# Reworked start-up of the first normalisation: load order, gain broadcast through the PE, statistics on GpSimd, and scratch and warm-up placement

A Trainium2 kernel in raw Bass, reviewed for correctness before it was run.

## The reference

~~~python
import jax, jax.numpy as jnp
from jax import lax
import numpy as np
D_MODEL = 1024
BATCH = 1
SEQ = 512
DEPTH = 2
HEAD_DIM = 64
D_CONV = 512
D_LRU = 512
N_CONV_GROUPS = D_CONV // HEAD_DIM
N_LRU_HEADS = D_LRU // HEAD_DIM
D_MIX = D_CONV + D_LRU
D_IN = 3 * D_CONV + 2 * D_LRU
CONV_A_WIDTH = 3
CONV_B_WIDTH = 4
LRU_C = 8.0
D_FF = 3072
N_EXPERTS = 8
TOP_K = 2
D_FF_EXPERT = 3584
MOE_BLOCK = 128
N_DENSE = (DEPTH + 1) // 2
N_MOE = DEPTH // 2
EPS = 1e-6
kernel_name = "hymba_conv_rglru_moe_trunk"
def rms_norm(x, g):
    x32 = x.astype(jnp.float32)
    y = x32 * lax.rsqrt(jnp.mean(x32 * x32, axis=-1, keepdims=True) + EPS)
    return (y * g.astype(jnp.float32)).astype(x.dtype)
def group_rms_norm(x, g, group):
    b, s, d = x.shape
    xg = x.astype(jnp.float32).reshape(b, s, d // group, group)
    xg = xg * lax.rsqrt(jnp.mean(xg * xg, axis=-1, keepdims=True) + EPS)
    return (xg.reshape(b, s, d) * g.astype(jnp.float32)).astype(x.dtype)
def causal_depthwise_conv(u, w, bias):
    k, c = w.shape
    y = lax.conv_general_dilated(
        u, w[:, None, :].astype(u.dtype), window_strides=(1,), padding=[(k - 1, 0)],
        dimension_numbers=("NWC", "WIO", "NWC"), feature_group_count=c)
    return y + bias.astype(u.dtype)
def rg_lru(x, w_r, b_r, w_i, b_i, lam):
    b, s, d = x.shape
    x32 = x.astype(jnp.float32)
    xh = x32.reshape(b, s, N_LRU_HEADS, HEAD_DIM)
    r = jax.nn.sigmoid(jnp.einsum("bshd,hde->bshe", xh, w_r.astype(jnp.float32)).reshape(b, s, d)
                       + b_r.astype(jnp.float32))
    i = jax.nn.sigmoid(jnp.einsum("bshd,hde->bshe", xh, w_i.astype(jnp.float32)).reshape(b, s, d)
                       + b_i.astype(jnp.float32))
    log_a = -LRU_C * r * jax.nn.softplus(-lam.astype(jnp.float32))
    a = jnp.exp(log_a)
    u = jnp.sqrt(-jnp.expm1(2.0 * log_a)) * (i * x32)
    def combine(left, right):
        a1, b1 = left
        a2, b2 = right
        return a1 * a2, a2 * b1 + b2
    _, h = lax.associative_scan(combine, (a, u), axis=1)
    return h.astype(x.dtype)
def hybrid_mixer(xn, w_in, conv_a_w, conv_a_b, conv_b_w, conv_b_b,
                 w_r, b_r, w_i, b_i, lam, g_mix, w_out):
    z = jnp.einsum("bsd,de->bse", xn, w_in)
    xa, gb, gc, xr, gr = jnp.split(
        z, [D_CONV, 2 * D_CONV, 3 * D_CONV, 3 * D_CONV + D_LRU], axis=-1)
    ya = gb * causal_depthwise_conv(gc * xa, conv_a_w, conv_a_b)
    yr = rg_lru(causal_depthwise_conv(xr, conv_b_w, conv_b_b), w_r, b_r, w_i, b_i, lam) * jax.nn.gelu(gr)
    y = jnp.concatenate([ya, yr], axis=-1)
    y = group_rms_norm(y, g_mix, HEAD_DIM)
    return jnp.einsum("bse,ed->bsd", y, w_out)
def swiglu(x, w1, w3, w2):
    h = jax.nn.silu(jnp.einsum("bsd,df->bsf", x, w1)) * jnp.einsum("bsd,df->bsf", x, w3)
    return jnp.einsum("bsf,fd->bsd", h, w2)
def moe_swiglu(x, w_router, w1, w3, w2):
    b, s, d = x.shape
    t = b * s
    xf = x.reshape(t, d)
    logits = jnp.einsum("td,de->te", xf.astype(jnp.float32), w_router.astype(jnp.float32))
    top_vals, top_idx = lax.top_k(logits, TOP_K)
    gates = jax.nn.softmax(top_vals, axis=-1)
    n_assign = t * TOP_K
    expert_ids = top_idx.reshape(-1).astype(jnp.int32)
    token_ids = jnp.arange(n_assign, dtype=jnp.int32) // TOP_K
    gate_flat = gates.reshape(-1)
    order = jnp.argsort(expert_ids)
    sorted_e = expert_ids[order]
    counts = jnp.bincount(expert_ids, length=N_EXPERTS)
    padded = (counts + MOE_BLOCK - 1) // MOE_BLOCK * MOE_BLOCK
    start = jnp.cumsum(counts) - counts
    pad_end = jnp.cumsum(padded)
    pad_start = pad_end - padded
    rank = jnp.arange(n_assign, dtype=jnp.int32) - start[sorted_e]
    dest = pad_start[sorted_e] + rank
    n_blocks = -(-n_assign // MOE_BLOCK) + N_EXPERTS
    cap = n_blocks * MOE_BLOCK
    buf_tok = jnp.zeros((cap,), jnp.int32).at[dest].set(token_ids[order])
    buf_gate = jnp.zeros((cap,), jnp.float32).at[dest].set(gate_flat[order])
    block_start = jnp.arange(n_blocks, dtype=jnp.int32) * MOE_BLOCK
    block_expert = jnp.minimum(jnp.searchsorted(pad_end, block_start, side="right"), N_EXPERTS - 1)
    xb = xf[buf_tok].reshape(n_blocks, MOE_BLOCK, d)
    def expert_block(args):
        xblk, e = args
        h = jax.nn.silu(xblk @ w1[e]) * (xblk @ w3[e])
        return h @ w2[e]
    yb = lax.map(expert_block, (xb, block_expert)).reshape(cap, d)
    yb = yb * buf_gate[:, None].astype(yb.dtype)
    out = jnp.zeros((t, d), x.dtype).at[buf_tok].add(yb.astype(x.dtype))
    return out.reshape(b, s, d)
def setup_inputs(seed: int = 0) -> dict:
    key = jax.random.key(seed)
    ks = jax.random.split(key, 24)
    f32 = jnp.float32
    def nrm(k, shape, fan_in):
        return jax.random.normal(k, shape, f32) * (fan_in ** -0.5)
    def gain(k, shape):
        return 1.0 + 0.05 * jax.random.normal(k, shape, f32)
    def small(k, shape):
        return 0.02 * jax.random.normal(k, shape, f32)
    u = jax.random.uniform(ks[10], (DEPTH, D_LRU), f32, 0.9, 0.999)
    s_root = u ** (1.0 / LRU_C)
    lam = jnp.log(s_root) - jnp.log1p(-s_root)
    return {
        "x": jax.random.normal(ks[0], (BATCH, SEQ, D_MODEL), f32),
        "norm_mix_g": gain(ks[1], (DEPTH, D_MODEL)),
        "w_in": nrm(ks[2], (DEPTH, D_MODEL, D_IN), D_MODEL),
        "conv_a_w": nrm(ks[3], (DEPTH, CONV_A_WIDTH, D_CONV), CONV_A_WIDTH),
        "conv_a_b": small(ks[4], (DEPTH, D_CONV)),
        "conv_b_w": nrm(ks[5], (DEPTH, CONV_B_WIDTH, D_LRU), CONV_B_WIDTH),
        "conv_b_b": small(ks[6], (DEPTH, D_LRU)),
        "lru_w_r": nrm(ks[7], (DEPTH, N_LRU_HEADS, HEAD_DIM, HEAD_DIM), HEAD_DIM),
        "lru_b_r": small(ks[8], (DEPTH, D_LRU)),
        "lru_w_i": nrm(ks[9], (DEPTH, N_LRU_HEADS, HEAD_DIM, HEAD_DIM), HEAD_DIM),
        "lru_b_i": small(ks[11], (DEPTH, D_LRU)),
        "lru_lambda": lam,
        "mix_out_g": gain(ks[12], (DEPTH, D_MIX)),
        "w_out": nrm(ks[13], (DEPTH, D_MIX, D_MODEL), D_MIX),
        "norm_ffn_g": gain(ks[14], (DEPTH, D_MODEL)),
        "ffn_w1": nrm(ks[15], (N_DENSE, D_MODEL, D_FF), D_MODEL),
        "ffn_w3": nrm(ks[16], (N_DENSE, D_MODEL, D_FF), D_MODEL),
        "ffn_w2": nrm(ks[17], (N_DENSE, D_FF, D_MODEL), D_FF),
        "router_w": nrm(ks[18], (N_MOE, D_MODEL, N_EXPERTS), D_MODEL),
        "expert_w1": nrm(ks[19], (N_MOE, N_EXPERTS, D_MODEL, D_FF_EXPERT), D_MODEL),
        "expert_w3": nrm(ks[20], (N_MOE, N_EXPERTS, D_MODEL, D_FF_EXPERT), D_MODEL),
        "expert_w2": nrm(ks[21], (N_MOE, N_EXPERTS, D_FF_EXPERT, D_MODEL), D_FF_EXPERT),
        "final_g": gain(ks[22], (D_MODEL,)),
    }
def reference(x, norm_mix_g, w_in, conv_a_w, conv_a_b, conv_b_w, conv_b_b,
              lru_w_r, lru_b_r, lru_w_i, lru_b_i, lru_lambda, mix_out_g, w_out,
              norm_ffn_g, ffn_w1, ffn_w3, ffn_w2, router_w, expert_w1, expert_w3,
              expert_w2, final_g):
    h = x
    for layer in range(DEPTH):
        hn = rms_norm(h, norm_mix_g[layer])
        h = h + hybrid_mixer(hn, w_in[layer], conv_a_w[layer], conv_a_b[layer],
                             conv_b_w[layer], conv_b_b[layer], lru_w_r[layer], lru_b_r[layer],
                             lru_w_i[layer], lru_b_i[layer], lru_lambda[layer],
                             mix_out_g[layer], w_out[layer])
        hn = rms_norm(h, norm_ffn_g[layer])
        j = layer // 2
        if layer % 2 == 0:
            h = h + swiglu(hn, ffn_w1[j], ffn_w3[j], ffn_w2[j])
        else:
            h = h + moe_swiglu(hn, router_w[j], expert_w1[j], expert_w3[j], expert_w2[j])
    return rms_norm(h, final_g)
_drawn_inputs = setup_inputs
def setup_inputs(seed=0):
    import zlib
    import numpy as np
    out = dict(_drawn_inputs(seed))
    spreads = {}
    factors = {'lru_b_r': 4.31, 'lru_b_i': 5.647}
    for name, (base, spread) in spreads.items():
        noise = np.random.default_rng([zlib.crc32(name.encode()), seed]).standard_normal(out[name].shape)
        drawn = base * np.exp(spread * noise) if base else spread * noise
        out[name] = __import__('jax').numpy.asarray(drawn.astype(out[name].dtype))
    for name, factor in factors.items():
        out[name] = (out[name] * factor).astype(out[name].dtype)
    return out
~~~

## The kernel before

This version passed the check below.

Parts that the change does not touch are left out, as marked.

~~~python
from contextlib import ExitStack
import concourse.bass as bass
from concourse import mybir
P = 128
F32 = mybir.dt.float32
F32R = mybir.dt.float32r
U32 = mybir.dt.uint32
I32 = mybir.dt.int32
ALU = mybir.AluOpType
ACT = mybir.ActivationFunctionType
AX = mybir.AxisListType.X
D = 1024
T = 512
KD = D // P
TB = T // P
LAYERS = 2
DC = 512
JT = DC // P
E = 8
EPS = 1e-6
RAW, CONV = 3, 6
UNIT = 2048
MIX_UNITS = 14
SECTIONS = (3, 4, 2, 0, 1)
OUT_ORDER = (0, 2, 3, 1)
FFN_G, MOE_G = 3072 // 256, 3584 // 256
HALF = T // 2
WIN = 176
EXT = WIN - P
MID = 152
WIDE = "wide"
GROUP = 512
GROUPS = 3584 // GROUP
UNITS = 6 * GROUPS
LEAD = 5
MORE = (2 * T - 1) // WIN
DEEP = (T - 1) // WIN
VIS = E + MORE
F0 = 2
FFN_BASE = MIX_UNITS
MIX1_BASE = FFN_BASE + 2 * 3 * FFN_G
MOE_BASE = MIX1_BASE + MIX_UNITS
MOE_F = F0 + 2 * 2 * FFN_G
BIG = 3.0e38
assert EXT <= P // 2
assert UNITS % CONV == 0 and CONV % RAW == 0 and CONV == 6
C_CAW, C_CAB, C_CBW, C_CBB, C_BR, C_BI, C_LAM, C_MG, C_END = 0, 24, 32, 64, 72, 80, 88, 96, 112
C_HBR, C_HBI, C_SP2 = 0, 8, 16
def build_program(nc, x, norm_mix_g, w_in, conv_a_w, conv_a_b, conv_b_w, conv_b_b, lru_w_r, lru_b_r,
                  lru_w_i, lru_b_i, lru_lambda, mix_out_g, w_out, norm_ffn_g, ffn_w1, ffn_w3, ffn_w2,
                  router_w, expert_w1, expert_w3, expert_w2, final_g, out):
    with ExitStack() as ctx:
        def sb(name, shape, dt):
            return ctx.enter_context(nc.sbuf_tensor(name, shape, dt))
        def sem(name):
            return ctx.enter_context(nc.semaphore(name))
# ... lines 57 to 59 left out
        XN = sb("XN", [P, 2, KD, T], F32R)
        RES = sb("RES", [P, TB, D], F32)
        OV = sb("OV", [P, 8192], F32)
# ... lines 63 to 69 left out
        RW = sb("RW", [P, KD, 2 * E], F32R)
        SM = sb("SM", [P, 64], F32)
# ... lines 72 to 80 left out
        PS = ctx.enter_context(nc.psum_tensor("PS", [P, 8, 512], F32))
        mhalf, eps1, tiny, warm = (small[:, i:i + 1] for i in range(4))
        Y = OV[:, 0:4096].rearrange("p (t n) -> p t n", t=KD)
# ... lines 84 to 86 left out
        BD = OV[:, 7168:8192].rearrange("p (g j n) -> p g j n", g=2, j=JT)
# ... lines 88 to 93 left out
        XF = XN.rearrange("p a k n -> p (a k n)")
        XX = XF[:, 0:2 * KD * WIN].rearrange("p (a k n) -> p a k n", a=2, k=KD)
# ... lines 96 to 122 left out
        pos = OV[:, 6912:6952]
        lamw = OV[:, 6656:6784]
        LT = OV[:, 5632:6144]
        S0 = OV[:, 4608:4608 + TB * WIN].rearrange("p (b n) -> p b n", b=TB)
        slots, tokf = OV[:, 5376:5376 + WIN], OV[:, 5568:5568 + TB]
        praw = OV[:, 6784:6848].rearrange("p (k e) -> p k e", k=KD)
        e_T = PS[:, 3, :].rearrange("p (c h n) -> p h c n", h=2, n=P // 2)[:, :, :, 0:EXT]
        e_X = XX.rearrange("p a (h c) n -> p a h c n", h=2)[:, :, :, :, P:WIN]
        x_tok = nc.dram_tensor("x_tok", [T, D], F32)
        x_half = x_tok[:, :].rearrange("t (h n) -> (t h) n", h=2)
        y_rows = nc.dram_tensor("y_rows", [VIS * WIN, D], F32)
        l_rows = nc.dram_tensor("l_rows", [WIN * VIS, 1], U32)
        names = """near_sel near_pos last_wout last_add last_ss last_xt last_T last_hi last_lo small_ok x0 x1 x2 x3 raw00 raw01 raw10 raw11 raw20 raw21 prm_in bd_in gB0_in gB_in gF_in rw_in
          const_ok bd_zero step prm_T prm_ok lam_exp sp_ok rw_hi rw_ok warm_up
          ss_done mean_done rs_done xt_done xT_done xhi_done xlo_done x_stored
          hi_done lo_done z_done xc_ready gr_used gc_used xa_used gate_done tr_done ti_done T_done S_done
          yout_done sq_done stat_done rt_done yn_done yhi_done ylo_done wout_done res_done
          w1_done w3_done w2_done c1_done s1_done sl_done c3_done s3_done hm_done hh_done hl_done
          hid_zero unit_used up_half a_free h_done T_ready hid_hi hid_ok w1_low w1_sum w1_silu w3_low w3_sum
          y_part y_evac gath_in gext_in gT_done ghi_done glo_done y_stored
          log_done log_sb log_T first_sel first_list gd_ok gate_exp sel_ok pos_done addr_ok list_zero zero_out list_out lists_in idx_ok turns sizes_ok table_ok
          fin0 fin1 fin2 fin3 fin_acc fin_ready out_done map_ok y_ext y_top ty_hi ty_lo t_done last_acc small_up map_step const_col add_half map_part iota_ok gate7_ok""".split()
        s = {n: sem(n) for n in names}
        def lanes(v):
            return v.rearrange("(k p) n -> p k n", p=P)
# ... lines 148 to 151 left out
        base_of = (0, MIX1_BASE)
        def x_home(n):
            q, b = n // TB, n % TB
            if q == 0:
                return x4[:, b, :]
            return xa[:, b, :] if q == 2 and b < 2 else xt[:, b % 2, :]
        def x_banks(n):
            b = n % 2
# ... lines 160 to 168 left out
        Y_TILES = ((4, 5, 0, 1), (6, 7, 2, 3))
        OUT_TILES = (0, 1, 4, 5, 6, 7, 2, 3)
# ... lines 171 to 214 left out
                visit(n_more + (E - 1), c)
            with eng.Else():
                visit(n_more + (E - 1), None)
        block = ctx.enter_context(nc.Block())
        @block.sync
        def _(sp):
            def load(u0, du, src, parts):
                for h in range(2):
                    if not (isinstance(du, int) and u0 + du < RAW):
                        sp.wait_ge(s["lo_done"], du * 2 + (2 * (u0 - RAW) + h + 1))
                    sp.dma_start(raw[:, u0 % RAW, half(h)].rearrange("p (a b) -> p a b", a=parts // 2),
                                 src[:, h * parts // 2:(h + 1) * parts // 2, :]).then_inc(s[f"raw{u0 % RAW}{h}"], 16)
            for b in range(TB):
                sp.dma_start(RES[:, b, :], x[0, b * P:(b + 1) * P, :]).then_inc(s[f"x{b}"], 16)
                if b == 1:
                    sp.dma_start(gB, norm_mix_g[0].partition_broadcast(P)).then_inc(s["gB0_in"], 16)
            def mixer_units(l):
                for i in range(10):
                    if l == 0 and i == 2:
                        for v, c in rows:
                            sp.dma_start(prow[c:c + v.shape[0], :], v).then_inc(s["prm_in"], 16)
                        sp.dma_start(praw, router_w[0].rearrange("(k p) e -> p k e", p=P)).then_inc(s["rw_in"], 16)
                    c = SECTIONS[i % 5] * DC + (i // 5) * 256
                    load(base_of[l] + i, 0, win_v[l][:, :, c:c + 256], KD)
                for i, o in enumerate(OUT_ORDER):
                    load(base_of[l] + 10 + i, 0, wout_v[l][:, 2 * o:2 * o + 2, :], 2)
            def group(u0, du, g, a1, a3, a2):
                load(u0, du, a1(bass.ds(g * 256, 256)), KD)
                load(u0 + 1, du, a3(bass.ds(g * 256, 256)), KD)
                load(u0 + 2, du, a2(bass.ds(g * 2, 2)), 2)
            def expert(i, e):
# ... lines 246 to 256 left out
                up_units(e3_v, 2, 0, i * UNITS)
                with sp.Fori(1, GROUPS) as g:
                    up_units(e1_v, -2, g, i * UNITS + g * 6)
                    up_units(e3_v, 0, g, i * UNITS + g * 6)
# ... lines 261 to 263 left out
            with sp.Fori(0, 2) as h:
                with sp.Fori(0, FFN_G) as g:
                    group(FFN_BASE, h * (3 * FFN_G) + g * 3, g, lambda c: w1_v[:, :, c], lambda c: w3_v[:, :, c],
                          lambda k: w2_v[:, k, :])
            mixer_units(1)
            with sp.Fori(0, E - 1) as v:
                expert(v, v)
            sp.wait_ge(s["table_ok"], 1)
            n_more = sp.value_load(table[0:1, 7:8], min_val=0, max_val=MORE)
            with sp.If(n_more > 0):
                with sp.Fori(0, MORE) as j:
                    with sp.If(j < n_more):
                        expert(j + (E - 1), sp.value_load(table[0:1, bass.ds(j, 1)], min_val=0, max_val=E - 1))
                    with sp.Else():
                        sp.nop()
            with sp.Else():
                sp.nop()
            expert(n_more + (E - 1), E - 1)
            for b in range(TB):
                for h in range(1 if b < TB - 1 else 2):
                    sp.wait_ge(s["fin_ready"], b + 1 + h)
                    c = slice(512 * h, 512 * h + 512) if b == TB - 1 else slice(0, D)
                    sp.dma_start(out[0, b * P:(b + 1) * P, c], RES[:, b, c]).then_inc(s["out_done"], 16)
            sp.wait_ge(s["out_done"], 16 * (TB + 1))
        @block.scalar
        def _(act):
            act.wait_ge(s["small_ok"], 3)
            act.activation(warm, mhalf, ACT.Square).then_inc(s["warm_up"], 1)
            for n in ("c1_done", "sl_done", "c3_done", "hh_done"):
                act.sem_inc(s[n], F0)
            act.sem_inc(s["a_free"], 1)
            def split(u0, du, q, halves=(0, 1)):
                r = u0 % RAW
                for h in halves:
                    act.wait_ge(s[f"raw{r}{h}"], q * 16 + 16 * (u0 // RAW + 1))
                    act.activation(whi[:, u0 % CONV, half(h)], raw[:, r, half(h)],
                                   ACT.Copy).then_inc(s["hi_done"], 1)
            def mix_split(l, i):
                mix_gate(act, l, i)
                split(base_of[l] + i, 0, 0)
            def squares(n, scratch):
                if n >= 2:
                    act.wait_ge(s["ss_done"], n - 1)
                act.activation(scratch, RES[:, n % TB, :], ACT.Square,
                               accum_out=SM[:, n:n + 1]).then_inc(s["ss_done"], 1)
            def last_squares():
                n = 4 * TB - 1
                scratch = junk[:, 1, :]
                act.wait_ge(s["ss_done"], n)
                act.activation(scratch[:, 0:512], RES[:, TB - 1, 0:512], ACT.Square,
                               accum_out=SM[:, n:n + 1]).then_inc(s["last_ss"], 1)
                act.wait_ge(s["res_done"], 2 * TB)
                act.activation(scratch[:, 512:1024], RES[:, TB - 1, 512:1024], ACT.Square,
                               accum_out=SM[:, 60:61]).then_inc(s["ss_done"], 1)
            def x_hi(n):
                b = n % TB
                if n == 4 * TB - 1:
                    for h in range(2):
                        if h:
                            act.wait_ge(s["xT_done"], n + 1)
                        else:
                            act.wait_ge(s["last_T"], 1)
                        act.activation(XN[:, 0, 4 * h:4 * h + 4, b * P:(b + 1) * P],
                                       PS[:, 6 + h, :].rearrange("p (k n) -> p k n", n=P),
                                       ACT.Copy).then_inc(s["xhi_done" if h else "last_hi"], 1)
                    return
                act.wait_ge(s["xT_done"], n + 1)
                src = PS[:, x_banks(n), :].rearrange("p a (k n) -> p (a k) n", n=P)
                act.activation(XN[:, 0, :, b * P:(b + 1) * P], src, ACT.Copy).then_inc(s["xhi_done"], 1)
            def start_norm():
                for b in range(TB):
                    act.wait_ge(s[f"x{b}"], 16)
                    squares(b, PS[:, 2 * (b % 2):2 * (b % 2) + 2, :].rearrange("p a n -> p (a n)"))
                for h in range(2):
                    x_hi(h)
                    split(0, 0, 0, (h,))
                split(1, 0, 0)
                x_hi(2)
                x_hi(3)
            def second_norm():
                x_hi(2 * TB)
                x_hi(2 * TB + 1)
                for b in (2, 3):
                    act.wait_ge(s["y_evac"], b + 1)
                    squares(2 * TB + b, junk[:, b % 2, :])
                x_hi(2 * TB + 2)
                x_hi(2 * TB + 3)
            def norm(q, ready):
                for b in range(TB):
                    if q == 3 and b == TB - 1:
                        act.wait_ge(s["last_add"], 1)
                        last_squares()
                        x_hi(q * TB + 2)
                        continue
                    act.wait_ge(*ready(b))
                    squares(q * TB + b, junk[:, b % 2, :])
                    for n in ((), (), (0, 1), (2,))[b]:
                        x_hi(q * TB + n)
                if q == 1:
                    act.wait_ge(s["wout_done"], TB)
                    split(FFN_BASE + 2, 0, 0)
                    act.activation(warm, mhalf, ACT.Silu).then_inc(s["warm_up"], 1)
                x_hi(q * TB + TB - 1)
# ... lines 367 to 382 left out
            def pair_squares(l, p):
# ... lines 384 to 386 left out
                t = Y_TILES[p // 2][2 * (p % 2)]
                act.activation(sq, Y[:, t:t + 2, :], ACT.Square).then_inc(s["sq_done"], 1)
            def pair_root(l, p):
                act.wait_ge(s["stat_done"], 4 * l + p + 1)
# ... lines 391 to 462 left out
            def silu(i, g, n):
                act.wait_ge(s["unit_used"], i * UNITS + g * 6 + (CONV + n))
                act.wait_ge(s["h_done"], i * GROUPS + g + 1)
                act.activation(sA, PS[:, 0, :], ACT.Silu).then_inc(s["a_free"], 1)
            def hidden_hi(i, g, bk):
                act.wait_ge(s["T_ready"], i * GROUPS + g + 1)
                act.activation(hidH, PS[:, bk, :], ACT.Copy).then_inc(s["hid_hi"], 1)
            def low_columns(i, g, u, part, pairs=(0, 1)):
                for p in pairs:
# ... lines 472 to 562 left out
            for l in range(LAYERS):
# ... lines 564 to 573 left out
                if l == 0:
                    act.wait_ge(s["rw_in"], 16)
                    act.activation(RW[:, :, 0:E], praw, ACT.Copy).then_inc(s["rw_hi"], 1)
                    act.wait_ge(s["sp_ok"], 1)
# ... lines 578 to 605 left out
            for t in range(4):
                act.activation(hidE3[:, t, :], ident[:, :], ACT.Copy).then_inc(s["hid_zero"], 1)
            act.wait_ge(s["hid_zero"], 4)
            first_windows(act, visit)
# ... lines 610 to 614 left out
        def _(dve):
# ... lines 616 to 620 left out
            def step(ins):
                steps[0] += 1
                ins.then_inc(s["step"], 1)
                dve.wait_ge(s["step"], steps[0])
            def split(u0, du, halves=(0, 1)):
                w = u0 % CONV
                for h in halves:
# ... lines 628 to 630 left out
            def mix_split(l, i):
                mix_gate(dve, l, i)
                split(base_of[l] + i, 0)
            def mean(n):
                dve.wait_ge(s["ss_done"], n + 1)
                dve.tensor_scalar(SM[:, 20 + n:21 + n], SM[:, n:n + 1], 1.0 / D, EPS, ALU.mult,
                                  ALU.add).then_inc(s["mean_done"], 1)
            def x_lo(n):
                b = n % TB
                if n == 4 * TB - 1:
                    for h in range(2):
                        if h:
                            dve.wait_ge(s["xhi_done"], n + 1)
                        else:
                            dve.wait_ge(s["last_hi"], 1)
                        o = slice(4 * h, 4 * h + 4), slice(b * P, (b + 1) * P)
                        dve.tensor_tensor(XN[:, 1, o[0], o[1]], PS[:, 6 + h, :].rearrange("p (k n) -> p k n", n=P),
                                          XN[:, 0, o[0], o[1]].bitcast(F32),
                                          ALU.subtract).then_inc(s["xlo_done" if h else "last_lo"], 1)
                    return
                dve.wait_ge(s["xhi_done"], n + 1)
                src = PS[:, x_banks(n), :].rearrange("p a (k n) -> p (a k) n", n=P)
                cols = slice(b * P, (b + 1) * P)
                dve.tensor_tensor(XN[:, 1, :, cols], src, XN[:, 0, :, cols].bitcast(F32),
                                  ALU.subtract).then_inc(s["xlo_done"], 1)
            def scaled(n):
                dve.wait_ge(s["rs_done"], n + 1)
                dve.scalar_tensor_tensor(x_home(n), RES[:, n % TB, :], SM[:, 40 + n:41 + n], gB, ALU.mult,
                                         ALU.mult).then_inc(s["xt_done"], 1)
            def start_norm():
                mean(0)
                dve.wait_ge(s["gB0_in"], 16)
                scaled(0)
                for n in (1, 2):
                    mean(n)
                    scaled(n)
                for h in range(2):
                    x_lo(h)
                    split(0, 0, (h,))
                mean(3)
                scaled(3)
                split(1, 0)
                x_lo(2)
                x_lo(3)
            def second_norm():
                for b in (2, 3):
                    mean(2 * TB + b)
                    scaled(2 * TB + b)
                x_lo(2 * TB + 2)
                x_lo(2 * TB + 3)
            def last_block():
                b, n = TB - 1, 4 * TB - 1
                for h in range(2):
# ... lines 684 to 686 left out
                    else:
                        dve.wait_ge(s["last_wout"], 1)
                    dve.tensor_tensor(RES[:, b, c], RES[:, b, c], PS[:, 2 + h, :],
                                      ALU.add).then_inc(s["res_done" if h else "last_add"], 1)
                dve.wait_ge(s["last_ss"], 1)
                step(dve.tensor_scalar(SM[:, 61:62], SM[:, n:n + 1], 1.0 / D, EPS, ALU.mult, ALU.add))
                dve.wait_ge(s["ss_done"], n + 1)
                dve.scalar_tensor_tensor(SM[:, 20 + n:21 + n], SM[:, 60:61], 1.0 / D, SM[:, 61:62], ALU.mult,
                                         ALU.add).then_inc(s["mean_done"], 1)
                dve.wait_ge(s["xT_done"], n - 1)
                dve.wait_ge(s["x_stored"], 16 * (TB - 2))
                dve.wait_ge(s["rs_done"], n + 1)
                for h in range(2):
                    c = slice(512 * h, 512 * h + 512)
                    dve.scalar_tensor_tensor(x_home(n)[:, c], RES[:, b, c], SM[:, 40 + n:41 + n], gB[:, c], ALU.mult,
                                             ALU.mult).then_inc(s["xt_done" if h else "last_xt"], 1)
                x_lo(n - 1)
            def norm(q, add):
                for b in range(TB):
# ... lines 706 to 712 left out
                    if b == 0:
                        dve.wait_ge(s["gB_in"], 16 * q)
                    if b >= 2:
                        dve.wait_ge(s["xT_done"], n - 1)
# ... lines 717 to 859 left out
            def gated(i, g, n):
# ... lines 861 to 863 left out
                dve.tensor_tensor(hM, PS[:, 2, :], sA, ALU.mult).then_inc(s["h_done"], 1)
            def hidden_lo(i, g, bk):
                dve.wait_ge(s["hid_hi"], i * GROUPS + g + 1)
                dve.tensor_tensor(hidL, PS[:, bk, :], hidH.bitcast(F32), ALU.subtract).then_inc(s["hid_ok"], 1)
            def heavy_sum(i, g, part, pairs=(0, 1)):
                for p in pairs:
# ... lines 870 to 988 left out
            def last_visit(i, c):
# ... lines 990 to 995 left out
                add_experts(3)
            def last_lo():
                for n, (part, low_part, first) in enumerate(((yExt, yExtLo, 6), (yTop, yTopLo, 4))):
                    for h in range(2):
# ... lines 1000 to 1018 left out
            for l in range(LAYERS):
# ... lines 1020 to 1035 left out
                if l == 0:
                    for h in range(2):
                        with dve.Fori(0, FFN_G // 2 - h) as g:
                            hidden(FFN_BASE + 3 + h * 3 * FFN_G, g * 6, F0 + h * 2 * FFN_G, g * 4, HALF)
                        if h:
                            mean(2 * TB)
                            mean(2 * TB + 1)
                            dve.wait_ge(s["gB_in"], 32)
                            scaled(2 * TB)
                            scaled(2 * TB + 1)
# ... lines 1046 to 1058 left out
            L = PS[:, 2, 0:TB * E].rearrange("p (b e) -> p b e", b=TB)
            eq, k1, L2, k2 = r3[2], r3[3], r3[4], r3[5]
            dve.wait_ge(s["log_T"], 1)
            dve.wait_ge(s["const_ok"], 4)
            dve.wait_ge(s["const_col"], 3)
            def pick(v, m, i, mask):
# ... lines 1065 to 1073 left out
            step(dve.tensor_reduce(above, eq, AX, ALU.add))
            dve.tensor_scalar(near, above, 2.0, None, ALU.is_lt).then_inc(s["near_sel"], 1)
            dve.wait_ge(s["near_pos"], 1)
            step(dve.tensor_copy(near_at, PS[:, 1, 40:44]))
            for b in range(TB):
# ... lines 1079 to 1169 left out
            last_lo()
            dve.wait_ge(s["gF_in"], 16)
            def add_last(b):
                dve.wait_ge(s["t_done"], b + 1)
                r = RES[:, b, :].rearrange("p (a n) -> p a n", a=2)
                dve.scalar_tensor_tensor(r, PS[:, 2 * b:2 * b + 2, :], gate7[:, b:b + 1], r, ALU.mult,
                                         ALU.add).then_inc(s["last_acc"], 1)
            def finish(b):
                n = 4 * TB + b
                dve.wait_ge(s["rs_done"], n + 1)
                for c in (slice(0, D),) if b < TB - 1 else (slice(0, 512), slice(512, D)):
                    dve.scalar_tensor_tensor(RES[:, b, c], RES[:, b, c], SM[:, 40 + n:41 + n], gF[:, c], ALU.mult,
                                             ALU.mult).then_inc(s["fin_ready"], 1)
            add_last(0)
            for b in range(1, TB):
                add_last(b)
                mean(4 * TB + b - 1)
                if b > 1:
                    finish(b - 2)
            mean(4 * TB + 3)
            finish(2)
            finish(3)
        @block.gpsimd
        def _(pool):
            def rsqrt(n):
                pool.wait_ge(s["mean_done"], n + 1)
                pool.tensor_tensor(SM[:, 40 + n:41 + n], SM[:, 20 + n:21 + n], mhalf, ALU.pow).then_inc(s["rs_done"], 1)
            def gain(q, g):
                pool.dma_start(gB, g.partition_broadcast(P)).then_inc(s["gB_in"], 16)
            def gate_weights(l):
                for n, w in enumerate((lru_w_r, lru_w_i)):
                    v = w[l].rearrange("(j two) d e -> two d j e", two=2)
                    for h in range(2):
                        pool.dma_start(BD[64 * h:64 * h + 64, n, :, 64 * h:64 * h + 64], v[h]).then_inc(s["bd_in"], 16)
            k = [0]
            def made(ins):
                k[0] += 1
                ins.then_inc(s["bd_zero"], 1)
            pool.memset(mhalf, -0.5).then_inc(s["small_ok"], 1)
            pool.memset(eps1, EPS).then_inc(s["small_ok"], 1)
            pool.memset(tiny, 1e-30).then_inc(s["small_ok"], 1)
            made(pool.memset(ident[:, :], 0.0))
            made(pool.memset(tri[:, :], 1.0))
            made(pool.memset(ones[:, :], 1.0))
            made(pool.memset(groups[:, :], 0.0))
            made(pool.memset(BD, 0.0))
            made(pool.memset(lists[:, :, :], 0))
            made(pool.iota(tok[:, :], pattern=[[P, TB]], base=0, channel_multiplier=1))
            pool.wait_ge(s["bd_zero"], k[0])
            made(pool.affine_select(out=ident[:, :], in_=ident[:, :], compare_op=ALU.not_equal, fill=1.0, base=0,
                                    pattern=[[-1, P]], channel_multiplier=1))
            made(pool.affine_select(out=tri[:, :], in_=tri[:, :], compare_op=ALU.is_gt, fill=0.0, base=0,
                                    pattern=[[1, P]], channel_multiplier=-1))
            pool.wait_ge(s["bd_zero"], k[0])
            made(pool.memset(groups[0:64, 0:64], 1.0 / 64))
            pool.wait_ge(s["bd_zero"], k[0])
            made(pool.memset(groups[64:P, 64:P], 1.0 / 64))
            pool.wait_ge(s["bd_zero"], k[0])
            pool.sem_inc(s["const_ok"], 1)
            pool.iota(pcol, pattern=[[0, 1]], base=0, channel_multiplier=1,
                      allow_small_or_imprecise_dtypes=True).then_inc(s["const_col"], 1)
            pool.wait_ge(s["const_col"], 1)
            pool.iota(pext[0:64], pattern=[[0, 1]], base=0, channel_multiplier=1,
                      allow_small_or_imprecise_dtypes=True).then_inc(s["const_col"], 1)
            pool.wait_ge(s["const_col"], 2)
            pool.iota(pext[64:P], pattern=[[0, 1]], base=0, channel_multiplier=1,
                      allow_small_or_imprecise_dtypes=True).then_inc(s["const_col"], 1)
            pool.wait_ge(s["const_col"], 3)
            pool.wait_ge(s["small_ok"], 3)
            for n in range(TB):
                rsqrt(n)
            gate_weights(0)
            pool.wait_ge(s["yout_done"], 6)
            gain(1, norm_ffn_g[0])
            for n in range(TB, 2 * TB):
                rsqrt(n)
            pool.wait_ge(s["w1_done"], F0 + 1)
            pool.memset(gath[:, 0, :], 0.0).then_inc(s["list_zero"], 1)
            pool.wait_ge(s["list_zero"], 1)
            y_v = y_rows[:, :].rearrange("(s v) n -> s v n", v=VIS)
            l_v = l_rows[:, :].rearrange("(s v) one -> s (v one)", v=VIS)
            blocks = ((0, P), (P, WIN))
            zeros = gath[:, 0:1, :]
# ... lines 1253 to 1259 left out
            pool.wait_ge(s["xt_done"], 8)
            gain(2, norm_mix_g[1])
            pool.wait_ge(s["gate_done"], 4)
            gate_weights(1)
# ... lines 1264 to 1268 left out
            pool.wait_ge(s["gate_done"], 8)
            pool.dma_start(gF, final_g.partition_broadcast(P)).then_inc(s["gF_in"], 16)
            pool.wait_ge(s["yout_done"], 14)
            gain(3, norm_ffn_g[1])
            pool.wait_ge(s["yout_done"], 16)
            pool.iota(eio, pattern=[[0, TB], [1, E]], base=0, channel_multiplier=0,
                      allow_small_or_imprecise_dtypes=True).then_inc(s["const_ok"], 1)
            pool.iota(slots, pattern=[[1, WIN]], base=0, channel_multiplier=0,
                      allow_small_or_imprecise_dtypes=True).then_inc(s["const_ok"], 1)
            pool.iota(tokf, pattern=[[P, TB]], base=0, channel_multiplier=1,
                      allow_small_or_imprecise_dtypes=True).then_inc(s["const_ok"], 1)
            for b in range(TB + 1):
                if b < TB:
# ... lines 1282 to 1339 left out
            pool.iota(toks, pattern=[[1, T]], base=0, channel_multiplier=0,
                      allow_small_or_imprecise_dtypes=True).then_inc(s["iota_ok"], 1)
            with pool.Fori(0, E - 1) as v:
                visit(v)
# ... lines 1344 to 1350 left out
                    pool.indirect_dma_start(fetched[2 * (b % 2) + n], None, y_rows[:, :],
                                            bass.IndirectOffsetOnAxis(addr[:, n, b:b + 1], 0)
                                            ).then_inc(s[f"fin{b}"], 16)
            for n in range(4 * TB, 5 * TB):
                rsqrt(n)
        @block.tensor
        def _(pe):
            for n in ("w1_done", "w3_done", "w2_done"):
                pe.sem_inc(s[n], F0)
            pe.sem_inc(s["unit_used"], CONV)
            def mm(out_, lhsT, rhs, start, stop):
                return pe.matmul(out_, lhsT, rhs, start=start, stop=stop, skip_group_check=True)
            def keep_busy(n, bk):
                for _ in range(n):
                    mm(PS[:, bk, 0:P], ident[:, :], ones[:, :], True, True)
            def x_T(q, b):
                n = q * TB + b
                if q == 2 and b < 2:
                    pe.wait_ge(s["s1_done"], MOE_F)
                    pe.wait_ge(s["s3_done"], MOE_F)
                elif q == 2:
                    pe.wait_ge(s["y_evac"], b + 1)
                elif b >= 2:
                    pe.wait_ge(s["xlo_done"], n - 1)
                elif q == 0:
                    pe.wait_ge(s["const_ok"], 1)
                else:
                    pe.wait_ge(s["yn_done"], 4 * q + 4)
# ... lines 1379 to 1382 left out
                for k in range(KD):
                    if n == 4 * TB - 1 and k % 4 == 0:
                        if k:
                            ins.then_inc(s["last_T"], 1)
                            pe.wait_ge(s["xt_done"], n + 1)
                        else:
                            pe.wait_ge(s["last_xt"], 1)
                    ins = pe.transpose(PS[:, x_banks(n).start + k // 4, (k % 4) * P:(k % 4 + 1) * P],
                                       x_home(n)[:, k * P:(k + 1) * P], ident[:, :])
# ... lines 1392 to 1411 left out
            def gate_mm(l, jj, c):
# ... lines 1413 to 1415 left out
                if j == 0:
                    pe.wait_ge(s["bd_in"], 64 * (l + 1))
                else:
                    pe.wait_ge(s["ti_done"], m)
                mm(PS[:, 4, :], BD[:, 0, j, :], xc[:, c, :], True, True)
                mm(PS[:, 5, :], BD[:, 1, j, :], xc[:, c, :], True, True).then_inc(s["gate_done"], 1)
            def stat(l, p):
                pe.wait_ge(s["sq_done"], 4 * l + p + 1)
# ... lines 1424 to 1427 left out
                for c in range(2):
                    ins = mm(PS[:, stat_banks(p).start + c, :], groups[:, :], sq[:, c, :], True, True)
                ins.then_inc(s["stat_done"], 1)
            def router(b):
                if b < TB - 1:
                    pe.wait_ge(s["xlo_done"], 3 * TB + b + 1)
                cols = slice(b * P, b * P + P)
                for k in range(KD):
                    if b == TB - 1 and k == 0:
                        pe.wait_ge(s["last_lo"], 1)
                    elif b == TB - 1 and k == 4:
                        pe.wait_ge(s["xlo_done"], 4 * TB)
                    mm(PS[0:E, b // 3, cols], RW[:, k, 0:E], XN[:, 0, k, cols], k == 0, False)
                    mm(PS[0:E, b // 3, cols], RW[:, k, E:2 * E], XN[:, 0, k, cols], False, False)
                    ins = mm(PS[0:E, b // 3, cols], RW[:, k, 0:E], XN[:, 1, k, cols], False, k == KD - 1)
                ins.then_inc(s["log_done"], 1)
            def mixer(l):
                if l == 0:
                    pe.wait_ge(s["const_ok"], 1)
                    keep_busy(10, 6)
                    x_T(0, 0)
                    x_T(0, 1)
                    pe.wait_ge(s["ss_done"], TB)
                    keep_busy(14, 3)
                pe.wait_ge(s["xlo_done"], 8 * l + 2)
                z_tile(l, 0, 0, 0, HALF)
                if l == 0:
                    x_T(0, 2)
                z_tile(l, 0, 1, 0, HALF)
                x_T(2 * l, 2 if l else 3)
                z_tile(l, 1, 0, 0, HALF)
                if l:
                    x_T(2, 3)
                else:
                    pe.wait_ge(s["prm_in"], 128)
                    pe.wait_ge(s["xlo_done"], 3)
                    pe.transpose(PS[:, 4, 0:C_END], prow[0:C_END, :],
                                 ident[0:C_END, 0:C_END]).then_inc(s["prm_T"], 1)
                z_tile(l, 1, 1, 0, HALF)
                pe.wait_ge(s["xlo_done"], 8 * l + 4)
# ... lines 1468 to 1485 left out
                for b, places in ((0, range(4)), (1, range(4)), (0, (4, 5)), (1, (4, 5)), (2, range(6)), (0, (6, 7)),
# ... lines 1487 to 1497 left out
                    if l and b == TB - 1:
                        for h in range(2):
                            for pos in places:
                                w = (base_of[l] + 10 + pos // 2) % CONV
                                for xs, ws in ((0, whi), (0, wlo), (1, whi)):
                                    a = (pos % 2) * D + h * 512
                                    ins = mm(PS[:, 2 + h, :], XN[:, xs, OUT_TILES[pos], cols], ws[:, w, a:a + 512],
                                             pos == 0 and xs == 0 and ws is whi, pos == 7 and xs == 1)
                            ins.then_inc(s["last_wout" if h == 0 else "wout_done"], 1)
                            if h == 0:
                                x_T(2 * l + 1, 0)
# ... lines 1509 to 1676 left out
            def group_down(i, g, ext):
# ... lines 1678 to 1682 left out
                m_down(i, g, 2, False, False, ext, (1, 2, 3))
            def m_T(i, g, bk):
                pe.wait_ge(s["h_done"], i * GROUPS + g + 2)
                for t in range(4):
# ... lines 1687 to 1763 left out
            keep_busy(4, 4)
            pe.wait_ge(s["near_sel"], 1)
            mm(PS[:, 1, 40:44], tri[:, :], near, True, False)
            for b in range(TB - 1):
                ins = mm(PS[:, 1, 41 + b:44], ones[:, :], near[:, b:b + 1].broadcast_to([P, TB - 1 - b]), False,
                         b == TB - 2)
            ins.then_inc(s["near_pos"], 1)
            keep_busy(8, 4)
            pe.wait_ge(s["first_sel"], 1)
# ... lines 1773 to 1780 left out
            mm(PS[:, 5, 0:32], ones[:, :], pre[:, 0:32], False, True)
            mm(PS[:, 5, 32:40], ones[:, :], pre[:, 32:40], True, True).then_inc(s["pos_done"], 1)
            keep_busy(2, 4)
            gT(0)
# ... lines 1785 to 1819 left out
_INS = ["x", "norm_mix_g", "w_in", "conv_a_w", "conv_a_b", "conv_b_w", "conv_b_b", "lru_w_r", "lru_b_r",
        "lru_w_i", "lru_b_i", "lru_lambda", "mix_out_g", "w_out", "norm_ffn_g", "ffn_w1", "ffn_w3", "ffn_w2",
        "router_w", "expert_w1", "expert_w3", "expert_w2", "final_g"]
def kernel(**inputs):
# ... lines 1824 to 1828 left out
    for name in _INS:
        a = np.ascontiguousarray(inputs[name])
        arrays[f"in_{name}"] = a
        args.append(nc.dram_tensor(f"in_{name}", a.shape, mybir.dt.from_np(a.dtype), kind="ExternalInput").ap())
    args.append(nc.dram_tensor("out_0", (1, T, D), F32, kind="ExternalOutput").ap())
# ... lines 1834 to 1837 left out
~~~

## The change

The change shortens the time before the first projection matmul. The token blocks are loaded in pairs around the first weight units. The first norm gain arrives as one row and is spread over 128 partitions in PSUM by a rank-1 matmul with `ones`. The mean and inverse root both run on GpSimd, and the first two blocks reach the PE before the sums of the last two are taken. The PE is kept warm on `ones`, which is now the first constant written.

~~~diff
--- before.py
+++ after.py
@@ -131,9 +131,9 @@
         x_tok = nc.dram_tensor("x_tok", [T, D], F32)
         x_half = x_tok[:, :].rearrange("t (h n) -> (t h) n", h=2)
         y_rows = nc.dram_tensor("y_rows", [VIS * WIN, D], F32)
         l_rows = nc.dram_tensor("l_rows", [WIN * VIS, 1], U32)
-        names = """near_sel near_pos last_wout last_add last_ss last_xt last_T last_hi last_lo small_ok x0 x1 x2 x3 raw00 raw01 raw10 raw11 raw20 raw21 prm_in bd_in gB0_in gB_in gF_in rw_in
+        names = """near_sel near_pos last_wout last_add last_ss last_xt last_T last_hi last_lo small_ok x0 x1 x2 x3 raw00 raw01 raw10 raw11 raw20 raw21 prm_in bd_in gB0_in gB0_ok gB_in gF_in rw_in ones_ok
           const_ok bd_zero step prm_T prm_ok lam_exp sp_ok rw_hi rw_ok warm_up
           ss_done mean_done rs_done xt_done xT_done xhi_done xlo_done x_stored
           hi_done lo_done z_done xc_ready gr_used gc_used xa_used gate_done tr_done ti_done T_done S_done
           yout_done sq_done stat_done rt_done yn_done yhi_done ylo_done wout_done res_done
@@ -223,14 +223,13 @@
                     if not (isinstance(du, int) and u0 + du < RAW):
                         sp.wait_ge(s["lo_done"], du * 2 + (2 * (u0 - RAW) + h + 1))
                     sp.dma_start(raw[:, u0 % RAW, half(h)].rearrange("p (a b) -> p a b", a=parts // 2),
                                  src[:, h * parts // 2:(h + 1) * parts // 2, :]).then_inc(s[f"raw{u0 % RAW}{h}"], 16)
-            for b in range(TB):
-                sp.dma_start(RES[:, b, :], x[0, b * P:(b + 1) * P, :]).then_inc(s[f"x{b}"], 16)
-                if b == 1:
-                    sp.dma_start(gB, norm_mix_g[0].partition_broadcast(P)).then_inc(s["gB0_in"], 16)
             def mixer_units(l):
                 for i in range(10):
+                    if l == 0 and i < 2:
+                        for b in (2 * i, 2 * i + 1):
+                            sp.dma_start(RES[:, b, :], x[0, b * P:(b + 1) * P, :]).then_inc(s[f"x{b}"], 16)
                     if l == 0 and i == 2:
                         for v, c in rows:
                             sp.dma_start(prow[c:c + v.shape[0], :], v).then_inc(s["prm_in"], 16)
                         sp.dma_start(praw, router_w[0].rearrange("(k p) e -> p k e", p=P)).then_inc(s["rw_in"], 16)
@@ -286,8 +285,9 @@
                     sp.dma_start(out[0, b * P:(b + 1) * P, c], RES[:, b, c]).then_inc(s["out_done"], 16)
             sp.wait_ge(s["out_done"], 16 * (TB + 1))
         @block.scalar
         def _(act):
+            act.dma_start(gB[0:1, :], norm_mix_g[0:1, :]).then_inc(s["gB0_in"], 16)
             act.wait_ge(s["small_ok"], 3)
             act.activation(warm, mhalf, ACT.Square).then_inc(s["warm_up"], 1)
             for n in ("c1_done", "sl_done", "c3_done", "hh_done"):
                 act.sem_inc(s[n], F0)
@@ -330,14 +330,20 @@
                 act.wait_ge(s["xT_done"], n + 1)
                 src = PS[:, x_banks(n), :].rearrange("p a (k n) -> p (a k) n", n=P)
                 act.activation(XN[:, 0, :, b * P:(b + 1) * P], src, ACT.Copy).then_inc(s["xhi_done"], 1)
             def start_norm():
-                for b in range(TB):
-                    act.wait_ge(s[f"x{b}"], 16)
-                    squares(b, PS[:, 2 * (b % 2):2 * (b % 2) + 2, :].rearrange("p a n -> p (a n)"))
-                for h in range(2):
-                    x_hi(h)
-                    split(0, 0, 0, (h,))
+                def sums(n, scratch):
+                    act.wait_ge(s[f"x{n}"], 16)
+                    act.activation(scratch, RES[:, n, :], ACT.Square,
+                                   accum_out=SM[:, n:n + 1]).then_inc(s["ss_done"], 1)
+                for n in range(2):
+                    sums(n, PS[:, 6 * n:6 * n + 2, :].rearrange("p a n -> p (a n)"))
+                split(0, 0, 0, (0,))
+                x_hi(0)
+                x_hi(1)
+                split(0, 0, 0, (1,))
+                for n in range(2, TB):
+                    sums(n, whi[:, 2 + n, 0:D])
                 split(1, 0, 0)
                 x_hi(2)
                 x_hi(3)
             def second_norm():
@@ -654,21 +660,20 @@
                 dve.tensor_tensor(XN[:, 1, :, cols], src, XN[:, 0, :, cols].bitcast(F32),
                                   ALU.subtract).then_inc(s["xlo_done"], 1)
             def scaled(n):
                 dve.wait_ge(s["rs_done"], n + 1)
-                dve.scalar_tensor_tensor(x_home(n), RES[:, n % TB, :], SM[:, 40 + n:41 + n], gB, ALU.mult,
+                gain = gB if n >= TB else PS[:, 2:4, :].rearrange("p a n -> p (a n)")
+                dve.scalar_tensor_tensor(x_home(n), RES[:, n % TB, :], SM[:, 40 + n:41 + n], gain, ALU.mult,
                                          ALU.mult).then_inc(s["xt_done"], 1)
             def start_norm():
-                mean(0)
-                dve.wait_ge(s["gB0_in"], 16)
+                dve.wait_ge(s["gB0_ok"], 1)
                 scaled(0)
-                for n in (1, 2):
-                    mean(n)
-                    scaled(n)
-                for h in range(2):
-                    x_lo(h)
-                    split(0, 0, (h,))
-                mean(3)
+                scaled(1)
+                split(0, 0, (0,))
+                x_lo(0)
+                x_lo(1)
+                split(0, 0, (1,))
+                scaled(2)
                 scaled(3)
                 split(1, 0)
                 x_lo(2)
                 x_lo(3)
@@ -1193,8 +1198,13 @@
         def _(pool):
             def rsqrt(n):
                 pool.wait_ge(s["mean_done"], n + 1)
                 pool.tensor_tensor(SM[:, 40 + n:41 + n], SM[:, 20 + n:21 + n], mhalf, ALU.pow).then_inc(s["rs_done"], 1)
+            def mean_rsqrt(n):
+                pool.wait_ge(s["ss_done"], n + 1)
+                pool.tensor_scalar(SM[:, 20 + n:21 + n], SM[:, n:n + 1], 1.0 / D, EPS, ALU.mult,
+                                   ALU.add).then_inc(s["mean_done"], 1)
+                rsqrt(n)
             def gain(q, g):
                 pool.dma_start(gB, g.partition_broadcast(P)).then_inc(s["gB_in"], 16)
             def gate_weights(l):
                 for n, w in enumerate((lru_w_r, lru_w_i)):
@@ -1204,14 +1214,14 @@
             k = [0]
             def made(ins):
                 k[0] += 1
                 ins.then_inc(s["bd_zero"], 1)
+            pool.memset(ones[:, :], 1.0).then_inc(s["ones_ok"], 1)
             pool.memset(mhalf, -0.5).then_inc(s["small_ok"], 1)
             pool.memset(eps1, EPS).then_inc(s["small_ok"], 1)
             pool.memset(tiny, 1e-30).then_inc(s["small_ok"], 1)
             made(pool.memset(ident[:, :], 0.0))
             made(pool.memset(tri[:, :], 1.0))
-            made(pool.memset(ones[:, :], 1.0))
             made(pool.memset(groups[:, :], 0.0))
             made(pool.memset(BD, 0.0))
             made(pool.memset(lists[:, :, :], 0))
             made(pool.iota(tok[:, :], pattern=[[P, TB]], base=0, channel_multiplier=1))
@@ -1236,9 +1246,9 @@
                       allow_small_or_imprecise_dtypes=True).then_inc(s["const_col"], 1)
             pool.wait_ge(s["const_col"], 3)
             pool.wait_ge(s["small_ok"], 3)
             for n in range(TB):
-                rsqrt(n)
+                mean_rsqrt(n)
             gate_weights(0)
             pool.wait_ge(s["yout_done"], 6)
             gain(1, norm_ffn_g[0])
             for n in range(TB, 2 * TB):
@@ -1359,11 +1369,11 @@
                 pe.sem_inc(s[n], F0)
             pe.sem_inc(s["unit_used"], CONV)
             def mm(out_, lhsT, rhs, start, stop):
                 return pe.matmul(out_, lhsT, rhs, start=start, stop=stop, skip_group_check=True)
-            def keep_busy(n, bk):
+            def keep_busy(n, bk, still=None):
                 for _ in range(n):
-                    mm(PS[:, bk, 0:P], ident[:, :], ones[:, :], True, True)
+                    mm(PS[:, bk, 0:P], (ident if still is None else still)[:, :], ones[:, :], True, True)
             def x_T(q, b):
                 n = q * TB + b
                 if q == 2 and b < 2:
                     pe.wait_ge(s["s1_done"], MOE_F)
@@ -1442,14 +1452,19 @@
                     ins = mm(PS[0:E, b // 3, cols], RW[:, k, 0:E], XN[:, 1, k, cols], False, k == KD - 1)
                 ins.then_inc(s["log_done"], 1)
             def mixer(l):
                 if l == 0:
-                    pe.wait_ge(s["const_ok"], 1)
-                    keep_busy(10, 6)
+                    pe.wait_ge(s["ones_ok"], 1)
+                    keep_busy(6, 4, ones)
+                    pe.wait_ge(s["gB0_in"], 16)
+                    for h in range(2):
+                        ins = mm(PS[:, 2 + h, :], ones[0:1, :], gB[0:1, 512 * h:512 * h + 512], True, True)
+                    ins.then_inc(s["gB0_ok"], 1)
+                    keep_busy(2, 4, ones)
                     x_T(0, 0)
                     x_T(0, 1)
-                    pe.wait_ge(s["ss_done"], TB)
-                    keep_busy(14, 3)
+                    pe.wait_ge(s["ss_done"], 1)
+                    keep_busy(10, 0, ones)
                 pe.wait_ge(s["xlo_done"], 8 * l + 2)
                 z_tile(l, 0, 0, 0, HALF)
                 if l == 0:
                     x_T(0, 2)
~~~

## The check

The check is the build for the chip, then a run in the instruction-level simulator with its race detector on. The run must end, and the outputs must be finite and agree with the reference within bounds. The ways it can end:

A. it passes
B. a data race: two accesses to the same memory (SBUF, PSUM or DRAM) that nothing orders, a PSUM bank conflict among them
C. a semaphore race: a wait that different increments can meet, or an increment or clear that is not ordered with a wait and can change what the wait sees
D. deadlock or hang: instructions wait on each other for ever, whether the build finds the cycle, the simulator stops, or the run times out
E. NaN or inf turns up in an output or on the way
F. wrong values: finite, but they differ from the reference by more than the check allows
G. a read of memory that was never written or still holds another tile's data, or an access out of bounds
H. the build refuses the kernel: no space, an operand or instruction that the hardware rules do not allow, or a check of the builder such as low-precision accumulation
I. the chip stops the program with an error

## The review, before the run

**Gain in PSUM banks 2 and 3.** The PE waits `gB0_in` 16, writes both banks in full with `ones[0:1, :]` (K=1, M=128, N=512 each), and raises `gB0_ok` on the second matmul. DVE waits `gB0_ok` 1 before `scaled(0)`. Every read element has been written, and a product with 1.0 keeps the gain. `scalar_tensor_tensor` has one PSUM tensor and one SBUF tensor; the Trainium skill's "PSUM — Partial Sum Buffer" allows one PSUM tensor input on VectorE.

The next PE write of banks 2 and 3 must follow `scaled(3)`. `x_T(0, 3)`, whose `xt_done` wait is in left-out lines, stands before `z_tile(l, 1, 0, ...)`. Only `z_tile(l, 0, 0)` and `z_tile(l, 0, 1)` come earlier. They are safe if they use banks 0 and 1. The bank map is left out, but blocks 2 and 3 are transposed into banks 4 to 7 between these tiles, so the four open tiles fit only in 0 to 3, and the natural order is 0, 1, 2, 3. This place deserves the least trust.

**Square scratch.**
- Block 0 uses banks 0-1. The PE's `keep_busy(10, 0, ones)` follows `ss_done` 1, so it is ordered.
- Block 1 uses banks 6-7. `x_T(0, 1)` writes them only after `xt_done` 2, hence `rs_done` 2 and `ss_done` 2. The early warm-up moved from bank 6 to bank 4.
- Blocks 2 and 3 use `whi[:, 4, 0:D]` and `whi[:, 5, 0:D]`. Units 4 and 5 are split later on ACT, after `x_hi(3)`. That waits `xT_done` 4, which follows `ss_done` 4, so even same-engine overwrites are ordered. An alias of `whi` that is live this early cannot be excluded from the visible lines, but none shows.
- Dropping the `ss_done` wait inside `sums` is sound because the four scratches are distinct.

**Semaphore counts.** `ss_done` still gets four increments from ACT. `mean_done` gets its first four from Pool and later ones from DVE. DVE's first own `mean` comes after `scaled(3)`, which waited `rs_done` 4, and Pool raised that after `mean_done` 4. No wait can be met by the wrong increment. Pool waits `mean_done` between its two dependent instructions, so the GpSimd rule on consecutive instructions is met. `hi_done` and `lo_done` keep the order unit 0 half 0, half 1, unit 1. By count there are 138 named semaphores.

**Constants.** `ones` left the `made` count, but `k[0]` follows by itself. The PE waits `ones_ok` before first use, and `ident` is still guarded by `const_ok` in `x_T` for q=0, b<2.

**gB.** Only partition 0 is loaded now, and no block below `TB` reads `gB` on DVE any more. `gain(1, ...)` waits `yout_done` 6, well after the PE's reads. The ACT transfer has matching shapes `[1, 1024]` and no cast.

**Deadlock.** SP waits on no compute before unit 3. ACT's `sums(0)` and `sums(1)` need only loads and `small_ok`. Pool gives `rs_done` 2; DVE gives `xt_done` 2 with no need of `hi_done`; the PE transposes; ACT runs `x_hi(0)` and `x_hi(1)`; DVE runs `x_lo`. `xlo_done` 2 then needs only `split(0)` half 0, which ACT issues before `x_hi(0)`. Blocks 2 and 3 follow: `sums(2)` and `sums(3)` stand before `x_hi(2)`, and `scaled(2)` and `scaled(3)` before `x_lo(2)`. There is no cycle.

**Numerics.** The mean formula is unchanged, and the accumulator is fp32 whatever the scratch dtype.

**Loads.** `RES` blocks keep one semaphore each. DVE reads them after `rs_done`, which follows ACT's wait on `x{b}`.

Chances: A 88, B 5, C 1, D 1, E 1, F 1, G 1, H 2, I 0.
Forecast: A

## The result

The version passed the check. It also gave the right result on a Trainium2 chip.

## Which parts matter

Each of these was run through the same check:

- the change without its part at lines 227 to 290 (from `for b in range(TB):`) of the kernel before: passed the check
- the change without its part at lines 334 to 670 (from `for b in range(TB):`) of the kernel before: read memory that it had not written, or went out of bounds ("RuntimeError: Attempt to read data for sbuf tensor OV (id: 11) accessed memory that's partially uninitialized")
- the change without its part at lines 1363 to 1451 (from `def keep_busy(n, bk):`) of the kernel before: failed with a data race ("PsumBankConflict: PSUM bank conflict (core 0): Activation WRITE(PS) and the earlier PE WRITE(PS) both use PSUM bank 6, partitions 0-31, and nothing orders them: the earlier instruction is PE instruction #10 and engine Activation is only synchronized with PE instructions through #0. Two engines may not access one 2048-byte PSUM bank within the same 32-partition quadrant at the same time, reads included and whether or not their bytes overlap (here partitions 0-127 on PE and 0-127 on Activation): the bank is one single-ported RAM per partition and the hardw")

## Why

The version holds because each resource the start-up moved was moved together with its users, and each move has its own ordering.

**The gain row.** `act.dma_start(gB[0:1, :], ...)` fills only partition 0. `scaled` therefore no longer reads `gB` for `n < TB`; it reads `PS[:, 2:4, :]`. The PE waits `gB0_in` 16, writes both banks in full, and `ins.then_inc(s["gB0_ok"], 1)` sits on the second matmul. DVE waits `gB0_ok` before `scaled(0)`.

The run without lines 334 to 670 went back to the old start-up on ACT and DVE and failed with an uninitialised read of `OV`. The old `scaled` reads all 128 partitions of `gB`, so the likely cause is the 127 partitions nobody loaded. That `gB` lies in `OV` is inferred, because its definition is left out.

**The square scratch and the warm-up.** In `sums(n, PS[:, 6 * n:6 * n + 2, :])`, trip n=0 uses banks 0-1 and trip n=1 uses banks 6-7. Banks 2-3 stay free for the gain.

The old warm-up, `keep_busy(10, 6)`, writes bank 6, and beside the new `sums` nothing would order it against ACT's block 1 scratch there. The run without lines 1363 to 1451 shows this as a bank conflict between ACT and PE on bank 6. Moving the early warm-up to bank 4 closes it. That part also holds the only visible increment of `gB0_ok`, so DVE would have had nothing to release it, but the conflict was reported first.

The later PE writes follow ACT. `keep_busy(10, 0, ones)` comes after `ss_done` 1. By the `xt_done` chain, `x_T(0, 1)` comes after `ss_done` 2, Pool's `rs_done` 2 and `scaled(1)`. The `xt_done` wait in `x_T` is in left-out lines.

**The other two scratches.** `whi[:, 4, 0:D]` and `whi[:, 5, 0:D]` are written before ACT splits units 4 and 5 into them. The four scratches are distinct, so the dropped `ss_done` wait inside `sums` costs nothing.

**Mean on Pool.** `mean_rsqrt` raises `mean_done`, and `rsqrt` waits for it before reading the value. DVE's next own `mean` stands after `scaled(3)`, which waits `rs_done` 4. Pool's four increments therefore come first, and the shared counter stays in order. Moving the first means back to DVE while Pool also makes them would give eight increments where four are expected (not run alone).

**Load order.** The run without lines 227 to 290 passed. It keeps the old block loads and the broadcast `gB` load from SP, which also gives `gB0_in` 16 and fills partition 0. The new load order and the one-row load are thus not needed for correctness.

**Not settled.** The banks of `z_tile` are left out. By the printed lines, the first projection tile can start before `scaled(2)` and `scaled(3)` have finished reading banks 2-3. The pass with the race detector shows that no unordered access was found there, but the printed lines do not show which banks keep them apart. No run measures the time saved.

## On a chip

This version also gave the right result on a Trainium2 chip, so little is open about its values. The Trainium skill's PSUM page says colliding engines can return wrong data, near the edge of the overlap even without an error, so bank order should rest on semaphores rather than on one clean run. Nothing shown measures whether the start-up became faster.

## The review in hindsight

The forecast was right. The deciding steps were following the gain through `gB0_in`, the two matmuls and `gB0_ok`, and noticing that "The early warm-up moved from bank 6 to bank 4". The bank 6 conflict in the run with the PE part left out confirms the second. The statement that "no block below `TB` reads `gB` on DVE any more" matches the uninitialised read in the run with the old start-up.

The place named for least trust, banks 2 and 3 against the first projection tiles, rested on an inferred bank map, and the review said so. The pass agrees with the inference without proving it. No real flaw is shown.

## What to carry to other kernels

When a scratch buffer moves to another PSUM bank, list every other engine's reads and writes of the new bank, warm-up matmuls included, and check what orders each against the scratch. A dummy result still uses the bank and can conflict.
When a load shrinks from all partitions to one row, check that every reader of the full tile was moved to the new source.
When the producer of a counted semaphore moves to another engine, check that the old engine's next increment is ordered after the new one's last.
